# A change to a kernel

A Trainium2 kernel in raw Bass. Each change is traced through the code before it is run; then its result is given, and at the end why.

## The inputs

From the reference program:

~~~python
D_MODEL = 1024
BATCH = 1
SEQ = 1024
DEPTH = 1
ATT_HEADS = 16
ATT_HEAD_DIM = 64
KV_LATENT = 128
IDX_HEADS = 8
IDX_DIM = 64
TOPK_MAX = 256
Q_BLOCK = 128
REL_BUCKETS = 32
REL_MAX_DIST = 128
SSM_INNER = 2 * D_MODEL
SSM_HEAD_DIM = 64
SSM_HEADS = SSM_INNER // SSM_HEAD_DIM
SSM_GROUPS = 4
SSM_HEADS_PER_GROUP = SSM_HEADS // SSM_GROUPS
SSM_STATE = 128
SSM_CONV = 4
SSM_CHUNK = 128
SSM_XBC = SSM_INNER + 2 * SSM_GROUPS * SSM_STATE
FFN_DIM = 2816
FFN_CONV = 3
EPS = 1e-6
IN_SPLITS = (
    ATT_HEADS * ATT_HEAD_DIM,
    KV_LATENT,
    IDX_HEADS * IDX_DIM,
    IDX_DIM,
    IDX_HEADS,
    SSM_INNER,
    SSM_XBC,
    SSM_HEADS,
    D_MODEL,
    D_MODEL,
)
IN_COLS = sum(IN_SPLITS)
MEM_TOKENS = 256
ROPE_THETA = 10000.0
RMS_EPS = 1e-6
NEG_INF = -1e30
MLA_HEADS = 8
Q_LORA = 256
KV_LORA = 128
MLA_NOPE = 64
MLA_ROPE = 32
MLA_QK = MLA_NOPE + MLA_ROPE
MLA_V = 64
MLA_W = MLA_HEADS * MLA_V
DIFF_HEADS = 4
DIFF_D = 32
DIFF_V = 2 * DIFF_D
MEM_HEADS = 4
def setup_inputs(seed=0):
    out = dict(first_inputs(seed))
    for name, value in second_inputs(seed + 1).items():
        if name != "x":
            out[name + "_2"] = value
    return out
def setup_inputs(seed=0):
    import zlib
    import numpy as np
    out = dict(_drawn_inputs(seed))
    spreads = {}
    factors = {'kv_norm': 5.002,
     'conv_ssm_b': 6.474,
     'conv_ffn_b': 7.479,
     'norm_g_2': 8.0,
     'mla_q_norm_g_2': 8.0,
     'mla_kv_norm_g_2': 8.0,
     'mla_qn_g_2': 8.0,
     'mla_kn_g_2': 8.0,
     'diff_qn_g_2': 8.0,
     'diff_kn_g_2': 8.0,
     'diff_lambda_2': 3.97,
     'diff_subln_g_2': 8.0,
     'mem_norm_g_2': 8.0,
     'mem_qn_g_2': 8.0,
     'mem_kn_g_2': 8.0}
    for name, (base, spread) in spreads.items():
        noise = np.random.default_rng([zlib.crc32(name.encode()), seed]).standard_normal(out[name].shape)
        drawn = base * np.exp(spread * noise) if base else spread * noise
        out[name] = __import__('jax').numpy.asarray(drawn.astype(out[name].dtype))
    for name, factor in factors.items():
        out[name] = (out[name] * factor).astype(out[name].dtype)
    return out
~~~

## The kernel

This version passes the check below. Parts that the changes do not touch are left out, as marked.

~~~python
# ... lines 1 to 3 stand in the diff
import concourse.bass as bass
from concourse import mybir
F32 = mybir.dt.float32
BF16 = mybir.dt.bfloat16
I32 = mybir.dt.int32
F32R = mybir.dt.float32r
ALU = mybir.AluOpType
ACT = mybir.ActivationFunctionType
AX = mybir.AxisListType
P = 128
S = 1024
D = 1024
TT = S // P
# ... lines 17 to 29 left out
XT = (INNER + 2 * GROUPS * 128) // P
# ... lines 31 to 33 left out
MEMT = 256
MLAH, NOPE, ROPE, MQK = 8, 64, 32, 96
DH, DD = 8, 32
MEMH = 4
# ... lines 38 to 41 left out
Kf = 1024
# ... lines 43 to 53 left out
def hybrid_two_blocks(nc, t):
    ctx = ExitStack()
    with ctx:
        def sb(name, shape, dt=F32):
            return ctx.enter_context(nc.sbuf_tensor(name, shape, dt))
        def sem(name):
            return ctx.enter_context(nc.semaphore(name))
# ... lines 61 to 68 left out
        def at(off, *shape):
            o, n = int(off * Kf), int(np.prod(shape))
            v = arena[:, o:o + n]
            if len(shape) == 2:
                v = v.rearrange("p (a b) -> p a b", b=shape[1])
            if len(shape) == 3:
                v = v.rearrange("p (a b c) -> p a b c", b=shape[1], c=shape[2])
            return v
# ... lines 77 to 79 left out
        after = scan[:, 1, :]
        ones = scan[:, 2, :]
        strip = sb("strip", [P, S], BF16)
# ... lines 83 to 92 left out
        negmax = sb("negmax", [P, 4])
        rsum = sb("rsum", [P, 8])
        rinv = sb("rinv", [P, 8])
        lam = sb("lam", [P, 8])
        negmax4, rsum4, rinv4 = [[stat[:, 98 + 12 * m + 4 * n:102 + 12 * m + 4 * n] for n in range(3)] for m in range(3)]
# ... lines 98 to 123 left out
        filled = [sem(f"filled{b}") for b in range(8)]
        evacuated = [sem(f"evacuated{b}") for b in range(8)]
        used = [0] * 8
# ... lines 127 to 134 stand in the diff
            owner[b:b + n] = [(b, used[b])] * n
            tile_of[name] = (b, used[b], n)
            return psum_of(name)
        def psum_of(name):
            b, _, n = tile_of[name]
            return psum[:, b, :] if n == 1 else psum[:, b:b + n, :].rearrange("p a b -> p (a b)")
        def full(name):
            return filled[tile_of[name][0]]
        def completed(name):
            return filled[tile_of[name][0]], tile_of[name][1]
        def empty(name):
            return evacuated[tile_of[name][0]]
        def written(name):
            return evacuated[tile_of[name][0]], tile_of[name][1] + 1
        def vacated(name, k=0):
            b, count = before[name][k]
            return evacuated[b], count + 1
# ... lines 152 to 190 left out
        def w_cols(name, w, k0, kn, lo, n, gate=0, split=False):
            weight(name, [(kn, n, 0, n, w[:, k0:k0 + kn, lo:lo + n])], gate, split)
        def w_wide(name, w, kn, lo, n, gate=0, split=False):
# ... lines 194 to 212 left out
        PH_MERGE, PH_OUT2 = 4, 10
# ... lines 214 to 218 left out
        for half in range(2):
# ... lines 220 to 235 left out
        for c, (lo, n) in enumerate(IN2):
# ... lines 237 to 239 left out
        w_o2 = kp(t["w_out_2"][0])
        for c in range(2):
# ... lines 242 to 248 stand in the diff
        consts_made = sem("consts_made")
        squared = sem("squared")
# ... lines 251 to 254 left out
        exp_ready = sem("exp_ready")
        probs_ready = sem("probs_ready")
# ... lines 257 to 288 left out
        trig = sem("trig")
        w_small_in = sem("w_small_in")
# ... lines 291 to 297 stand in the diff
        out_done = sem("out_done")
        hT = at(0, KT, S)
# ... lines 300 to 364 left out
        memx, memT, memkv, kmT = (at(8, 2, D), at(10, KT, MEMT), at(40, 2, 512),
# ... lines 366 to 368 left out
        h3hi, h3lo = [[rounded(off + k) for k in range(KT)] for off in (0, 16)]
        hs3, junkG = at(38, 2, D), at(24, D)
        pA, pB, zT = at(8, TT, 416), at(24, TT, 1024), at(32, KT, S)
# ... lines 372 to 375 left out
        vM = at(12, TT, 512)
        qTm, kTm = at(0, MLAH, S), at(16, MLAH, S)
        cqT, ckv2T = at(41, 2, S), at(43, S)
# ... lines 379 to 386 stand in the diff
        stat_col, stat_n, stat_at = {}, {}, {}
        squared_n = {}
# ... lines 389 to 434 left out
        def bc(ap, n, axis=2):
            shape = list(ap.shape)
            return ap.unsqueeze(axis).broadcast_to(shape[:axis] + [n] + shape[axis:])
        block = ctx.enter_context(nc.Block())
        def chunks(n):
            return [(lo, min(n, lo + 512)) for lo in range(0, n, 512)]
        def unit(ph, i, nk, q, k, v, **more):
            return dict(ph=ph, i=i, nk=nk, q=q, k=k, v=v, **more)
        units1 = []
        for h in range(HEADS):
            for i in range(TT):
                r, j = 64 * (h % 2), h // 2
                units1.append(unit(
                    "a", i, i + 1, qstack[h % 2][:, i * P:(i + 1) * P],
# ... lines 449 to 486 stand in the diff
        summed_at1 = {n + PV_LAG1: n for n in sweeps1}
# ... lines 488 to 505 stand in the diff
            eng.drain()
            eng.sem_inc(phase_done, 1)
        @block.tensor
        def _(pe):
            def mm(out, lhsT, rhs, start=True, stop=True):
                return pe.matmul(out, lhsT, rhs, start=start, stop=stop)
# ... lines 512 to 519 stand in the diff
                last.then_inc(full(name), 1)
            def stationary_weights(name, wnames, xT, both=False):
                for wn in wnames:
                    pe.wait_ge(*loaded(wn))
                if both:
                    out2 = bank(name, 2)
                    pe.wait_ge(*vacated(name))
                    pe.wait_ge(*vacated(name, 1))
                for half in range(2):
                    if both:
                        out = out2[:, half * 512:half * 512 + 512]
                    else:
                        out = bank((*name, half))
                        pe.wait_ge(*vacated((*name, half)))
# ... lines 534 to 540 left out
                    if not both:
                        last.then_inc(full((*name, half)), 1)
                if both:
                    last.then_inc(full(name), 1)
# ... lines 545 to 550 left out
            def stationary_parts(name, wnames, xhigh, xlow, key=None, n0=0):
# ... lines 552 to 554 left out
                pe.wait_ge(*vacated(name))
                pe.wait_ge(*vacated(name, 1))
# ... lines 557 to 566 left out
                last.then_inc(full(name), 1)
# ... lines 568 to 570 left out
            def token_rows_parts(name, n, kn, xhigh, xlow, key=None):
                outs = [bank((*name, tt)) for tt in range(TT)]
                for tt in range(TT):
                    pe.wait_ge(*vacated((*name, tt)))
                for k in range(kn):
# ... lines 576 to 580 left out
                    for tt in range(TT):
                        here = slice(tt * P, (tt + 1) * P)
# ... lines 583 to 629 left out
            for i in range(2, TT):
                for h in range(IDXH):
                    r, nk = 64 * (h % 2), (i + 1) * P
# ... lines 633 to 802 left out
            for c in range(2):
# ... lines 804 to 806 left out
                for k in range(FT):
# ... lines 808 to 812 left out
                    for tt in range(TT):
                        here = slice(tt * P, (tt + 1) * P)
                        last = three(outs[tt], ah[:, here], al[:, here], wh[:, k % 2, :], wl[:, k % 2, :],
                                     k == 0, k == FT - 1)
                        if k == FT - 1:
                            last.then_inc(full(("dn", c, tt)), 1)
# ... lines 819 to 848 left out
            for tt in range(TT + 1):
                if tt < TT:
                    here = slice(tt * P, (tt + 1) * P)
                    out = bank(("uq", tt), 2)
                    pe.wait_ge(*vacated(("uq", tt)))
                    pe.wait_ge(*vacated(("uq", tt), 1))
# ... lines 855 to 857 left out
                    last.then_inc(full(("uq", tt)), 1)
                    out = bank(("ukv", tt), 2)
                    pe.wait_ge(*vacated(("ukv", tt)))
                    pe.wait_ge(*vacated(("ukv", tt), 1))
                    for lo, hi in chunks(D):
                        last = mm(out[:, lo:hi], ckv2T[:, here], wukv[:, lo:hi])
                    last.then_inc(full(("ukv", tt)), 1)
                if tt == 0:
                    continue
                for key, src, n in (("qTm", qtok, 2 * tt - 2), ("kTm", ktok, 2 * tt - 1)):
                    pe.wait_ge(heads_ready, 4 + n)
                    for half in range(2):
                        out = bank((key, tt - 1, half))
                        pe.wait_ge(*vacated((key, tt - 1, half)))
                        for m in range(4):
                            h = 4 * half + m
                            last = tr(out[0:MQK, m * P:(m + 1) * P], src[(tt - 1) % 2][:, h * MQK:(h + 1) * MQK])
# ... lines 875 to 926 stand in the diff
                token_rows_parts(("o2", c), 512, 8, y2hi, y2lo, "y2" if c == 0 else None)
        @block.sync
        def _(sp):
# ... lines 930 to 932 left out
            for name, m, r0, n in COLS:
                sp.dma_start(row_stage[r0:r0 + n, m, :], row_ap(name)).then_inc(consts_in, 16)
# ... lines 935 to 945 left out
            def relative_bias():
                sp.wait_ge(*written("bias"))
# ... lines 948 to 989 left out
        def _(pool):
            def power(*names):
                for name in names:
                    pool.wait_ge(mean_ready, stat_n[name])
                    v = stat_of(name)
                    pool.tensor_tensor(out=v, in0=v, in1=neghalf[:, 0:1].broadcast_to(list(v.shape)),
                                       op=ALU.pow).then_inc(rstd_ready, 1)
# ... lines 997 to 1040 left out
            for n in range(NG + 5):
                c, g = n // GROUPS, n % GROUPS
                if n < NG:
                    if n >= 2:
                        pool.wait_ge(*completed(("sg", (n - 2) // GROUPS, (n - 2) % GROUPS)))
                    pool.tensor_tensor(out=step[n % 2].rearrange("p (h l) -> p h l", l=P), in0=bc(tri[:, :], HPG, 1),
                                       in1=bc(adt[:, c, HPG * g:HPG * (g + 1)], P), op=ALU.mult).then_inc(step_made, 1)
# ... lines 1048 to 1085 left out
            for n in range(TT + 2):
                if n < TT:
                    power(("x3", n))
                if n >= 2:
                    power(("h3", n - 2))
            split_weights((("in2", 0), 6))
            split_weights(*[(("in2", 1), k) for k in range(0, 8, 2)])
            power("cc")
            split_weights(*[(("in2", 2), k) for k in range(0, 8, 2)])
            split_weights(*[("z2", j) for j in range(4)])
            power("dd")
            split_weights(*[("z2", j) for j in range(4, KT)])
            power("mqm")
            end_phase(pool)
            for tt in range(TT):
# ... lines 1101 to 1108 stand in the diff
            split_weights(*[(("o2", 1), k) for k in range(0, 8, 2)])
        @block.scalar
        def _(act):
            def copy(out, name, src=None, func=ACT.Copy, scale=1.0):
                act.wait_ge(*completed(name))
                src = psum_of(name) if src is None else src
                act.activation(out, src, func, scale=scale).then_inc(empty(name), 1)
            def high_part(out, src):
                return act.activation(out, src, ACT.Copy).then_inc(high_made, 1)
            def square_sum(name, src, junk, k=None):
                act.drain()
                ins = act.activation(junk, src, ACT.Square, accum_out=stat_of(name, k))
                return ins
            def scale_tile(name, key, src, buf, tt, first=False):
# ... lines 1123 to 1126 left out
                act.activation(buf[:, tt % 2, :], src, ACT.Copy, scale=r).then_inc(scaled, 1)
# ... lines 1128 to 1149 left out
            for i in range(2, TT):
                for h in range(IDXH):
                    if n >= 2:
                        act.wait_ge(relu_used, n - 1)
                    nk = (i + 1) * P
# ... lines 1155 to 1203 left out
            for s in range(STEPS1):
                if s in stacked_at1:
                    stack_highs(stacked_at1[s])
                if s < N1:
# ... lines 1208 to 1210 left out
                    act.activation(p, p, ACT.Exp, scale=-1.0, bias=negmax[:, s % 4:s % 4 + 1],
                                   accum_out=rsum[:, s % 8:s % 8 + 1]).then_inc(exp_ready, 1)
                if s in turned_at1:
# ... lines 1214 to 1217 left out
                    for grp in range(last_group(u) + 1):
# ... lines 1219 to 1221 left out
                        off = pT1_columns(u, 4 * grp) + (u["i"] % 4) * P / Kf
                        copy(at(off, 4, step_)[:, 0:m, 0:P], name,
                             psum_of(name)[:, 0:m * P].rearrange("p (a b) -> p a b", b=P))
                if s - 1 in summed_at1:
                    u = units1[summed_at1[s - 1]]
                    name, h = sweep_of(u), u["h"]
                    here = slice(512 * (u["i"] // 4), 512 * (u["i"] // 4) + 512)
# ... lines 1229 to 1391 left out
            for x in (0, 1, 2, 3, 6, 7):
                for half in range(2):
                    name = ("dT", x, half)
                    scale = -DD ** -0.5 if x < 2 else 1.0 if x < 4 else -64 ** -0.5
# ... lines 1396 to 1403 left out
            for tt in range(TT + 1):
                if tt < TT:
                    if tt >= 2:
                        act.wait_ge(*completed(("qTm", tt - 2, 1)))
# ... lines 1408 to 1412 left out
                    if tt >= 2:
                        act.wait_ge(*completed(("kTm", tt - 2, 1)))
# ... lines 1415 to 1417 left out
                    act.activation(vM[:, tt, :].rearrange("p (h c) -> p h c", c=64), src[:, :, 64:128], ACT.Copy)
                    act.activation(kh[:, :, 64:96], bc(pA[:, tt, 384:416], MLAH, 1), ACT.Copy)
# ... lines 1420 to 1422 left out
                if tt == 0:
                    continue
                for n, (key, dst) in enumerate((("qTm", qTm), ("kTm", kTm))):
                    for half in range(2):
                        name = (key, tt - 1, half)
                        copy(dst[0:MQK, 4 * half:4 * half + 4, (tt - 1) * P:tt * P], name,
                             psum_of(name)[0:MQK, :].rearrange("p (a b) -> p a b", b=P), scale=head_gain[0:MQK, n:n + 1])
# ... lines 1430 to 1472 stand in the diff
            act.dma_start(xo.rearrange("p a n -> p (a n)"), x3_d).then_inc(back_in[3], 16)
            for k in range(KT):
                high_part(y2hi[k], zT[:, k, :])
        @block.vector
        def _(dve):
            def tt_(out, a, b, op):
                return dve.tensor_tensor(out=out, in0=a, in1=b, op=op)
            def stt(out, a, scalar, b, op0, op1):
                return dve.scalar_tensor_tensor(out=out, in0=a, scalar=scalar, in1=b, op0=op0, op1=op1)
            def mean(name, n):
                v = stat_of(name)
                dve.tensor_scalar(v, v, 1.0 / n, EPS, ALU.mult, ALU.add).then_inc(mean_ready, 1)
            def heads(ap, n):
                return ap.rearrange("p (h c) -> p h c", h=n)
            def with_gain(key, dst, m, col, tiles):
                for tt in tiles:
                    for half in range(2):
# ... lines 1490 to 1492 left out
                        tt_(dst[:, 4 * half:4 * half + 4, tt * P:(tt + 1) * P], src, bc(g, P), ALU.mult).then_inc(empty((key, tt, half)), 1)
# ... lines 1494 to 1496 left out
            for b in range(8):
                dve.sem_inc(evacuated[b], 1)
            dve.wait_ge(*completed("cols"))
            src = psum_of("cols")
            for m, r in enumerate(COL_ROWS):
                ins = dve.tensor_copy(cols[:, m, 0:r], src[:, m * P:m * P + r])
            ins.then_inc(empty("cols"), 1)
            dve.wait_ge(*completed("bias"))
            dve.tensor_copy(bias_row[0:HEADS, :], psum_of("bias")[0:HEADS, 0:384]).then_inc(empty("bias"), 1)
# ... lines 1506 to 1519 left out
            tt_(c_lat, c_lat, bc(stat_of("ckv"), LAT), ALU.mult).then_inc(heads_ready, 1)
            n = 0
            for i in range(2, TT):
                nk = (i + 1) * P
# ... lines 1524 to 1819 left out
            for n in range(2):
                dve.tensor_tensor_reduce(out=dsq[:, 32 * n:32 * n + 32], in0=lamv[:, 2 * n, :], in1=lamv[:, 2 * n + 1, :],
                                         scale=1.0, scalar=0.0, op0=ALU.mult, op1=ALU.add, accum_out=lam[:, n:n + 1])
            dve.drain()
            dve.sem_inc(angle, 1)
            for k in range(2, FT):
                hi, lo = act_parts[1][k % 2]
# ... lines 1827 to 1910 left out
            for tt in range(TT):
                q = heads(pB[:, tt, 768:1024], 4)
                ins = tt_(q, q, bc(r_mqn, 4, 1), ALU.mult)
            ins.then_inc(heads_ready, 1)
            dve.drain()
            end_phase(dve)
            def head_squares(tt):
                for n, (key, name, w) in enumerate((("mq", ("uq", tt), MQK), ("mk", ("ukv", tt), 128))):
                    squares = psum_of(name)[:, 0:MLAH * w].rearrange("p (h c) -> p h c", c=w)[:, :, 0:MQK]
                    dve.wait_ge(sq_made, 2 * tt + n + 1)
                    dve.reduce_sum(stat_of((key, tt)), squares, axis=AX.X).then_inc(empty(name), 1)
# ... lines 1922 to 1924 left out
            for tt in range(TT):
                sides = (("mq", qtok[tt % 2], r_qn), ("mk", ktok[tt % 2], r_kn))
                for key, x, gain in sides:
                    xh = heads(x, MLAH)
                    dve.wait_ge(*rooted((key, tt)))
                    tt_(xh, xh, bc(stat_of((key, tt)), MQK), ALU.mult)
                    dve.drain()
                    tt_(xh[:, :, NOPE:MQK], xh[:, :, NOPE:MQK], bc(gain[:, NOPE:MQK], MLAH, 1), ALU.mult)
                    dve.drain()
                    rotate(xh[:, :, 64:96].rearrange("p h (a c) -> p h a c", a=2), tt, MLAH, htmp).then_inc(heads_ready, 1)
                    dve.drain()
                if tt < TT - 1:
                    head_squares(tt + 1)
# ... lines 1938 to 1993 stand in the diff
                    if s == pair_end[j] + 3:
                        dve.wait_ge(*completed(("ss", j)))
# ... lines 1996 to 2006 stand in the diff
                            stt(odT[:, j, here], psum_of(name), sub_gain, odT[:, j, here],
                                ALU.mult, ALU.mult).then_inc(empty(name), 1)
                            dve.drain()
                            tt_(zT[:, 4 + j, here], zT[:, 4 + j, here], odT[:, j, here], ALU.mult)
            end_phase(dve)
            dve.wait_ge(phase_done, 4 * 10)
            for k in range(KT):
                low_part(("y2", k), y2lo[k], zT[:, k, :], y2hi[k])
            dve.wait_ge(back_in[3], 16)
# ... lines 2016 to 2035 left out
~~~

## The check

Each version is built for the chip and then run in the instruction-level simulator with its race detector on. The run must end, and the outputs must be finite and agree with the reference within bounds. A version can fail by a data race, a semaphore race, a deadlock, NaN or inf, wrong values, a read of memory that it has not written, or a refusal by the build. The simulator fills memory that was never written with NaN and refuses most reads of bytes that still belong to an earlier tile.

## Change 1, to the kernel above

~~~diff
--- before.py
+++ after.py
@@ -1,3 +1,4 @@
+import itertools
 import math
 from contextlib import ExitStack
 import numpy as np
@@ -127,8 +128,8 @@
         owner = [(b, 0) for b in range(8)]
         turn = [0]
         tile_of, before = {}, {}
-        def bank(name, n=1):
-            b = turn[0] if turn[0] + n <= 8 else 0
+        def bank(name, n=1, place=None):
+            b = place if place is not None else turn[0] if turn[0] + n <= 8 else 0
             turn[0] = (b + n) % 8
             before[name] = owner[b:b + n]
             used[b] += 1
@@ -242,7 +243,7 @@
             for k in range(0, 8, 2):
                 first = c == 0 and k < 4
                 weight((("o2", c), k), [(2, 512, 0, 512, w_o2[:, k:k + 2, 512 * c:512 * c + 512])],
-                       ("PV", "m", MLAH - 1, 1) if first else PH_OUT2, True, k if first else None)
+                       ("PV", "m", MLAH // 2 - 1, 3) if first else PH_OUT2, True, k if first else None)
         x_in = [sem(f"x_in{i}") for i in range(TT)]
         consts_in = sem("consts_in")
         rows_in = sem("rows_in")
@@ -291,7 +292,12 @@
         heads_ready = sem("heads_ready")
         sq_ready = sem("sq_ready")
         sq_made = sem("sq_made")
-        maximum4 = sem("maximum4")
+        maximum2 = sem("maximum2")
+        exp2_ready = sem("exp2_ready")
+        sums2_ready = sem("sums2_ready")
+        second_scaled = sem("second_scaled")
+        probs2_ready = sem("probs2_ready")
+        probs4_ready = sem("probs4_ready")
         stack_high = sem("stack_high")
         stack_ready = sem("stack_ready")
         uk_doubled = sem("uk_doubled")
@@ -379,8 +385,8 @@
         wuq, wukv = at(44, 2, 768), at(45.5, D)
         qtok, ktok = [at(46.5, 768), at(48, 768)], [at(47.25, 768), at(11.25, 768)]
         htmp = at(48.75, 256)
-        probs2 = [at(off, S) for off in (47, 48, 8, 9, 10, 11)] + [at(off, S) for off in range(8)]
-        pT2 = [at(41, 4, 512), at(43, 8, 512)]
+        probs2 = [[at(off, S) for off in offs] for offs in ((8, 9), (10, 11), (0, 1), (2, 3), (4, 5), (6, 7))]
+        pT2 = [[41 + 1.5 * m for m in range(2)], [44 + 2 * m for m in range(2)]]
         odT, odsq, rs_wide = at(16, 2, S), at(18, 2, S), at(20, 2, TT, P)
         xo = at(24, TT, D)
         y2hi, y2lo = [[rounded(off + k) for k in range(KT)] for off in (0, 32)]
@@ -449,38 +455,36 @@
                     lambda lo, hi, h=h: (kshi[h % 2][:, lo:hi], kslo[h % 2][:, lo:hi]),
                     lambda b, j=j: v[:, j, b * P:(b + 1) * P], h=h,
                     mask=strip[:, (7 - i) * P:S] if i < 2 else negmask[:, score_off[i]:score_off[i] + (i + 1) * P]))
-        N1, N_MLA = len(units1), MLAH * TT
-        subs2 = []
-        for h in range(MLAH):
+        N1 = len(units1)
+        units2 = []
+        for j in range(MLAH // 2):
             for i in range(TT):
-                subs2.append(unit(
-                    "m", i, i + 1, qTm[0:MQK, h, i * P:(i + 1) * P],
-                    lambda lo, hi, h=h: kTm[0:MQK, h, lo:hi],
-                    lambda b, h=h: vM[:, b, (h // 2) * P:(h // 2 + 1) * P], h=h, mask=strip[:, (7 - i) * P:S]))
-        for h in range(DH // 2):
+                units2.append(dict(
+                    ph="m", j=j, i=i, nk=i + 1, lanes=(0, 1), sums=True,
+                    q=[qTm[0:MQK, 2 * j + m, i * P:(i + 1) * P] for m in range(2)],
+                    k=lambda m, lo, hi, j=j: kTm[0:MQK, 2 * j + m, lo:hi],
+                    v=lambda m, b, j=j: vM[:, b, (2 * j + m) * 64:(2 * j + m) * 64 + 64]))
+        N_MLA = len(units2)
+        for j in range(DH // 4):
             for i in range(TT):
-                for m in (2 * h, 2 * h + 1):
-                    r, j = 32 * (m % 4), m // 4
-                    subs2.append(unit(
-                        "d", i, i + 1, pB[r:r + 32, i, j * P:(j + 1) * P],
-                        lambda lo, hi, r=r, j=j: pB[r:r + 32, lo // P:hi // P, 256 + j * P:256 + (j + 1) * P],
-                        lambda b, h=h: pB[:, b, 512 + (h // 2) * P:512 + (h // 2 + 1) * P], h=h, m=m,
-                        mask=strip[:, (7 - i) * P:S]))
-        for h in range(MEMH):
-            for i in (3, 7):
-                r, j = 64 * (h % 2), h // 2
-                subs2.append(unit(
-                    "e", i, 2 * 4, [pB[r:r + 64, i - 3 + n, 768 + j * P:768 + (j + 1) * P] for n in range(4)],
-                    kmT[r:r + 64, j, :],
-                    lambda b, h=h: memkv[:, b, 256 + (h // 2) * P:256 + (h // 2 + 1) * P], h=h, four=len(subs2) % 3))
-        def first_map(u):
-            return u["ph"] == "d" and u["m"] % 2 == 0
+                for h in (2 * j, 2 * j + 1):
+                    units2.append(dict(
+                        ph="d", j=j, i=i, nk=i + 1, h=h, lanes=(h % 2,), sums=h % 2 == 1,
+                        q=[pB[64 * (h % 2) + 32 * m:64 * (h % 2) + 32 * m + 32, i, j * P:(j + 1) * P] for m in range(2)],
+                        k=lambda m, lo, hi, h=h, j=j: pB[64 * (h % 2) + 32 * m:64 * (h % 2) + 32 * m + 32, lo // P:hi // P,
+                                                         256 + j * P:256 + (j + 1) * P],
+                        v=lambda m, b, j=j: pB[:, b, 512 + (2 * j + m) * 64:512 + (2 * j + m) * 64 + 64]))
+        N_DIFF = len(units2)
+        for j in range(MEMH // 2):
+            for i in range(1, TT, 2):
+                units2.append(dict(
+                    ph="e", j=j, i=i, nk=2, lanes=(0, 1), sums=True,
+                    q=[[pB[64 * m:64 * m + 64, i - 1 + n, 768 + j * P:768 + (j + 1) * P] for n in range(2)] for m in range(2)],
+                    k=[kmT[64 * m:64 * m + 64, j, :] for m in range(2)],
+                    v=lambda m, b, j=j: memkv[:, b, 256 + (2 * j + m) * 64:256 + (2 * j + m) * 64 + 64]))
+        N2 = len(units2)
         def sweep_of(u):
             return "PV", u["ph"], u["h"], u["i"] // 4
-        blocks2 = [n for n, u in enumerate(subs2) if not first_map(u)]
-        subs4 = [n for n, u in enumerate(subs2) if u["ph"] == "e"]
-        sweeps2 = [n for n in blocks2 if subs2[n]["i"] % 4 == 3]
-        T_LAG, PV_LAG = 5, 7
         sweeps1 = [n for n, u in enumerate(units1) if u["i"] % 4 == 3]
         T_LAG1, PV_LAG1 = 4, 6
         turned_at1 = {n + T_LAG1: n for n in range(N1)}
@@ -488,18 +492,34 @@
         STEPS1 = N1 + PV_LAG1 + 1
         stacked_at1 = {TT * h + 2: h + 1 for h in range(HEADS - 1)}
         split_at1 = {16 * j + 15 + PV_LAG1 + 10: j for j in range(KT - 1)}
-        def probs_slot(n):
-            return n % 6 if n < N_MLA else 6 + (n - N_MLA) % 8
-        def held_by(s):
-            return s - 6 if 6 <= s < N_MLA else s - 8 if s >= N_MLA + 8 else None
-        def sweep_before(n):
-            done = [m for m in sweeps2 if m < n and subs2[m]["i"] // 4 == subs2[n]["i"] // 4]
-            return sweep_of(subs2[done[-1]]) if done else None
-        turned_at = {n + T_LAG: n for n in blocks2}
-        summed_at = {n + PV_LAG: n for n in sweeps2}
-        STEPS2 = len(subs2) + PV_LAG + 2
-        pair_end = {j: max(n for n in sweeps2 if subs2[n]["ph"] == "d" and subs2[n]["h"] == 2 * j + 1) + PV_LAG + 1
+        def lag2(n):
+            return 2 if n < N_MLA else 3
+        turned_at = {n + lag2(n): n for n in range(N2)}
+        summed_at = {n + lag2(n) + 1: n for n, u in enumerate(units2) if u["i"] % 2 and u["sums"]}
+        pair_end = {j: max(s for s, n in summed_at.items() if units2[n]["ph"] == "d" and units2[n]["j"] == j) + 1
                     for j in range(2)}
+        STEPS2 = max(N2 + lag2(N2 - 1) + 3, pair_end[1] + 8)
+        def summed(n):
+            u = units2[n]
+            return "PV", u["ph"], u["j"], u["i"] // 2
+        def same_area(n):
+            u = units2[n]
+            done = [m for m in summed_at.values() if m < n and summed(m) != summed(n)
+                    and units2[m]["i"] // 2 % 2 == u["i"] // 2 % 2]
+            return summed(max(done)) if done else None
+        def probs_of(n):
+            return probs2[n % 2 if n < N_MLA else 2 + n % 4]
+        def held_by(n):
+            m = n - 2 if n < N_MLA else n - 4
+            return m if m >= 0 and (n < N_MLA) == (m < N_MLA) else None
+        def pT2_at(u, m, b):
+            return pT2[u["i"] // 2 % 2][m] + b * 256 / Kf
+        def scores2_bank(n):
+            return (0, 4) if units2[n]["nk"] > 4 else (2 * (n % 2), 2)
+        def scores2_of(n):
+            return psum_of(("S2", n)).rearrange("p (m k) -> p m k", m=2)
+        maxima = list(itertools.accumulate(1 if u["ph"] == "e" else 2 for u in units2))
+        turned_probs = list(itertools.accumulate(len(u["lanes"]) for u in units2[:N_DIFF]))
         def last_group(u):
             return (u["nk"] - 1) // 4
         def end_phase(eng):
@@ -512,8 +532,8 @@
             def tr(out, src):
                 n = src.shape[0]
                 return pe.transpose(out, src, ident[0:n, 0:n])
-            def four(name, blocks):
-                out = bank(name)
+            def four(name, blocks, place=None):
+                out = bank(name, 1, place)
                 pe.wait_ge(*vacated(name))
                 for n, src in enumerate(blocks):
                     last = tr(out[:, n * P:(n + 1) * P], src)
@@ -875,52 +895,69 @@
                         last.then_inc(full((key, tt - 1, half)), 1)
             end_phase(pe)
             pe.wait_ge(phase_done, 4 * 9)
+            def scores2(n):
+                u, name = units2[n], ("S2", n)
+                place, banks = scores2_bank(n)
+                bank(name, banks, place)
+                for k in range(banks):
+                    pe.wait_ge(*vacated(name, k))
+                out = scores2_of(n)
+                if u["ph"] == "e":
+                    for k in range(2):
+                        for m in range(2):
+                            last = mm(out[:, m, k * MEMT:(k + 1) * MEMT], u["q"][m][k], u["k"][m])
+                else:
+                    for lo, hi in chunks(u["nk"] * P):
+                        for m in range(2):
+                            last = mm(out[:, m, lo:hi], u["q"][m], u["k"](m, lo, hi))
+                last.then_inc(full(name), 1)
+            turns = 0
             for s in range(STEPS2):
-                if s < len(subs2):
-                    u, name = subs2[s], ("S", N1 + s)
-                    out = bank(name, 1 if u["nk"] <= 4 else 2)
-                    pe.wait_ge(*vacated(name))
-                    pe.wait_ge(*vacated(name, -1))
-                    if u["ph"] == "e":
-                        for n, q in enumerate(u["q"]):
-                            last = mm(out[:, n * MEMT:(n + 1) * MEMT], q, u["k"])
-                    else:
-                        for lo, hi in chunks(u["nk"] * P):
-                            last = mm(out[:, lo:hi], u["q"], u["k"](lo, hi))
-                    last.then_inc(full(name), 1)
+                if s < N_MLA:
+                    scores2(s)
                 if s in turned_at:
                     n = turned_at[s]
-                    u = subs2[n]
-                    probs = probs2[probs_slot(n)]
-                    pe.wait_ge(probs_ready, N1 + blocks2.index(n) + 1)
-                    for grp in range(last_group(u) + 1):
-                        spots = [2 * m + grp for m in range(4)] if u["ph"] == "e" else range(4 * grp, min(4 * grp + 4, u["nk"]))
-                        four(("T", N1 + n, grp), [probs[:, b * P:(b + 1) * P] for b in spots])
+                    u = units2[n]
+                    for m in u["lanes"]:
+                        probs = probs_of(n)[m if u["ph"] != "d" else 1]
+                        if u["ph"] == "e":
+                            pe.wait_ge(probs4_ready, 2 * (n - N_DIFF) + m + 1)
+                            four(("T2", n, m, 0), [probs[:, (2 * k + b) * P:(2 * k + b + 1) * P] for b in range(2) for k in range(2)],
+                                 4 + turns % 3)
+                            turns += 1
+                            continue
+                        pe.wait_ge(probs2_ready, turned_probs[n] - len(u["lanes"]) + u["lanes"].index(m) + 1)
+                        for grp in range(last_group(u) + 1):
+                            four(("T2", n, m, grp), [probs[:, b * P:(b + 1) * P] for b in range(4 * grp, min(4 * grp + 4, u["nk"]))],
+                                 4 + turns % 3)
+                            turns += 1
                 if s in summed_at:
                     n = summed_at[s]
-                    u, name = subs2[n], sweep_of(subs2[n])
-                    first = 4 * (u["i"] // 4)
-                    pT = pT2[u["i"] // 4]
-                    pe.wait_ge(*written(("T", N1 + n, last_group(u))))
-                    out = bank(name)
+                    u, name = units2[n], summed(n)
+                    pe.wait_ge(*written(("T2", n, 1, last_group(u))))
+                    out = bank(name, 1, 7)
                     pe.wait_ge(*vacated(name))
-                    keys = 2 if u["ph"] == "e" else u["nk"]
-                    for b in range(keys):
-                        lo = max(0, b - first) * P if u["ph"] != "e" else 0
-                        last = mm(out[:, lo:512], u["v"](b), pT[:, b, lo:512], b == 0, b == keys - 1)
+                    for b in range(u["nk"]):
+                        lo = P if b == u["i"] and u["ph"] != "e" else 0
+                        for m in range(2):
+                            last = mm(out[64 * m:64 * m + 64, lo:256], u["v"](m, b), at(pT2_at(u, m, b) + lo / Kf, 256 - lo),
+                                      b == 0, b == u["nk"] - 1)
                     last.then_inc(full(name), 1)
+                if N_MLA <= s < N2:
+                    scores2(s)
                 for j in range(2):
                     if s == pair_end[j] + 2:
                         pe.wait_ge(sub_squared, j + 1)
-                        out = bank(("ss", j))
+                        out = bank(("ss", j), 1, 7)
                         pe.wait_ge(*vacated(("ss", j)))
                         for tt in range(TT):
                             last = mm(out[:, 2 * tt:2 * tt + 2], odsq[:, j, tt * P:(tt + 1) * P], head_pair)
                         last.then_inc(full(("ss", j)), 1)
-                    if s == pair_end[j] + 8:
+                    if s == pair_end[j] + 6:
                         pe.wait_ge(sub_spread, j + 1)
                         for half in range(2):
-                            four(("sr", j, half), [rs_wide[:, j, 4 * half + n, :] for n in range(4)])
+                            four(("sr", j, half), [rs_wide[:, j, 4 * half + n, :] for n in range(4)], 4 + turns % 3)
+                            turns += 1
             end_phase(pe)
             pe.wait_ge(phase_done, 4 * 10)
             for c in range(2):
@@ -1101,8 +1138,22 @@
                 power(("mq", tt), ("mk", tt))
             end_phase(pool)
             pool.wait_ge(phase_done, 4 * 9)
+            for n in range(N_MLA, N2):
+                if n == N_MLA + 24:
+                    power(("sub", 0))
+                u, c = units2[n], 2 * n
+                pool.wait_ge(sums2_ready, n + 1)
+                if u["ph"] == "d":
+                    p1 = probs_of(n)[1][:, 0:u["nk"] * P]
+                    pool.tensor_scalar(p1, p1, rinv[:, c % 8 + 1:c % 8 + 2], lam[:, 4:5], ALU.mult, ALU.mult).then_inc(second_scaled, 1)
+                else:
+                    for m in range(2):
+                        for k in range(2):
+                            p = probs_of(n)[m][:, k * MEMT:(k + 1) * MEMT]
+                            ins = pool.tensor_scalar(p, p, rinv4[n % 3][:, 2 * m + k:2 * m + k + 1], None, ALU.mult)
+                        ins.then_inc(probs4_ready, 1)
+            power(("sub", 1))
             split_weights(*[(("o2", 0), k) for k in (0, 2)])
-            power(("sub", 0), ("sub", 1))
             end_phase(pool)
             pool.wait_ge(phase_done, 4 * 10)
             split_weights(*[(("o2", 0), k) for k in (4, 6)])
@@ -1430,43 +1481,51 @@
             end_phase(act)
             act.wait_ge(phase_done, 4 * 9)
             for s in range(STEPS2):
-                if s < len(subs2):
-                    u, g = subs2[s], N1 + s
-                    p = probs2[probs_slot(s)][:, 0:u["nk"] * P]
-                    if u["ph"] == "e":
-                        act.wait_ge(maximum4, subs4.index(s) + 1)
-                        held = held_by(s)
-                        if not first_map(subs2[held]):
-                            act.wait_ge(*completed(("T", N1 + held, last_group(subs2[held]))))
-                        for n in range(4):
-                            ins = act.activation(p[:, n * MEMT:(n + 1) * MEMT], psum_of(("S", g))[:, n * MEMT:(n + 1) * MEMT],
-                                                 ACT.Exp, scale=-1.0, bias=negmax4[u["four"]][:, n:n + 1],
-                                                 accum_out=rsum4[u["four"]][:, n:n + 1])
-                        act.drain()
-                        act.sem_inc(empty(("S", g)), 1)
-                        act.sem_inc(exp_ready, 1)
-                    else:
-                        act.wait_ge(*written(("S", g)))
-                        act.activation(p, p, ACT.Exp, scale=-1.0, bias=negmax[:, s % 4:s % 4 + 1],
-                                       accum_out=rsum[:, s % 8:s % 8 + 1]).then_inc(exp_ready, 1)
                 if s in turned_at:
                     n = turned_at[s]
-                    u = subs2[n]
-                    pT = pT2[u["i"] // 4]
-                    if (u["i"] % 4 == 0 or u["ph"] == "e") and sweep_before(n) is not None:
-                        act.wait_ge(*completed(sweep_before(n)))
-                    here = slice((u["i"] % 4) * P, (u["i"] % 4 + 1) * P)
-                    for grp in range(last_group(u) + 1):
-                        name = ("T", N1 + n, grp)
-                        if u["ph"] == "e":
-                            copy(pT[:, grp, :], name)
-                            continue
-                        m = min(4, u["nk"] - 4 * grp)
-                        copy(pT[:, 4 * grp:4 * grp + m, here], name,
-                             psum_of(name)[:, 0:m * P].rearrange("p (a b) -> p a b", b=P))
+                    u = units2[n]
+                    if same_area(n) is not None:
+                        act.wait_ge(*completed(same_area(n)))
+                    here = slice((u["i"] % 2) * P, (u["i"] % 2 + 1) * P)
+                    for m in u["lanes"]:
+                        for grp in range(last_group(u) + 1):
+                            name = ("T2", n, m, grp)
+                            if u["ph"] == "e":
+                                copy(at(pT2_at(u, m, 0), 512), name)
+                                continue
+                            w = min(4, u["nk"] - 4 * grp)
+                            copy(at(pT2_at(u, m, 4 * grp), 4, 256)[:, 0:w, here], name,
+                                 psum_of(name)[:, 0:w * P].rearrange("p (a b) -> p a b", b=P))
+                if s < N2:
+                    u = units2[s]
+                    if u["ph"] == "e":
+                        act.wait_ge(maximum2, maxima[s])
+                        for m in range(2):
+                            held = held_by(s)
+                            if m in units2[held]["lanes"] or m == 1:
+                                act.wait_ge(*completed(("T2", held, m if m in units2[held]["lanes"] else 0, last_group(units2[held]))))
+                            for k in range(2):
+                                c = 2 * m + k
+                                ins = act.activation(probs_of(s)[m][:, k * MEMT:(k + 1) * MEMT],
+                                                     scores2_of(s)[:, m, k * MEMT:(k + 1) * MEMT], ACT.Exp, scale=-1.0,
+                                                     bias=negmax4[s % 3][:, c:c + 1], accum_out=rsum4[s % 3][:, c:c + 1])
+                        ins.then_inc(exp2_ready, 1)
+                        act.drain()
+                        act.sem_inc(empty(("S2", s)), 1)
+                    else:
+                        for m in range(2):
+                            c = 2 * s + m
+                            if m == 0:
+                                act.wait_ge(maximum2, maxima[s] - 1)
+                            else:
+                                act.wait_ge(*written(("S2", s)))
+                            p = probs_of(s)[m][:, 0:u["nk"] * P]
+                            ins = act.activation(p, p, ACT.Exp, scale=-1.0, bias=negmax[:, c % 4:c % 4 + 1],
+                                                 accum_out=rsum[:, c % 8:c % 8 + 1])
+                        ins.then_inc(exp2_ready, 1)
                 for j in range(2):
-                    if s == pair_end[j] + 1:
-                        act.wait_ge(*written(("PV", "d", 2 * j + 1, 1)))
+                    if s == pair_end[j]:
+                        act.wait_ge(*written(("PV", "d", j, 3)))
                         act.activation(odsq[:, j, :], odT[:, j, :], ACT.Square).then_inc(sub_squared, 1)
             end_phase(act)
             act.wait_ge(phase_done, 4 * 10)
@@ -1938,56 +1997,53 @@
             end_phase(dve)
             dve.wait_ge(phase_done, 4 * 9)
             for s in range(STEPS2):
-                if s < len(subs2):
-                    u, name = subs2[s], ("S", N1 + s)
+                if 1 <= s <= N2:
+                    n = s - 1
+                    u, c = units2[n], 2 * n
+                    dve.wait_ge(exp2_ready, n + 1)
+                    if u["ph"] == "e":
+                        dve.reciprocal(rinv4[n % 3], rsum4[n % 3]).then_inc(sums2_ready, 1)
+                    else:
+                        dve.reciprocal(rinv[:, c % 8:c % 8 + 2], rsum[:, c % 8:c % 8 + 2]).then_inc(sums2_ready, 1)
+                    if u["ph"] == "m":
+                        dve.drain()
+                        for m in range(2):
+                            p = probs_of(n)[m][:, 0:u["nk"] * P]
+                            dve.tensor_scalar(p, p, rinv[:, (c + m) % 8:(c + m) % 8 + 1], None, ALU.mult).then_inc(probs2_ready, 1)
+                if s < N2:
+                    u, name = units2[s], ("S2", s)
                     w = u["nk"] * P
                     dve.wait_ge(*completed(name))
-                    held = held_by(s)
                     if u["ph"] == "e":
-                        dve.tensor_reduce(negmax4[u["four"]], psum_of(name).rearrange("p (a b) -> p a b", b=MEMT),
-                                          axis=AX.X, op=ALU.min).then_inc(maximum4, 1)
+                        dve.tensor_reduce(negmax4[s % 3], psum_of(name).rearrange("p (a b) -> p a b", b=MEMT),
+                                          axis=AX.X, op=ALU.min).then_inc(maximum2, 1)
                     else:
-                        if held is not None and not first_map(subs2[held]):
-                            dve.wait_ge(*completed(("T", N1 + held, last_group(subs2[held]))))
-                        dve.tensor_tensor_reduce(
-                            out=probs2[probs_slot(s)][:, 0:w], in0=psum_of(name)[:, 0:w], in1=u["mask"], scale=1.0, scalar=3e38,
-                            op0=ALU.add, op1=ALU.min, accum_out=negmax[:, s % 4:s % 4 + 1]).then_inc(empty(name), 1)
-                n = s - 2
-                if n in blocks2 and subs2[n]["ph"] == "e":
-                    p = probs2[probs_slot(n)].rearrange("p (a b) -> p a b", b=MEMT)
-                    r4 = rinv4[subs2[n]["four"]]
-                    dve.wait_ge(exp_ready, N1 + n + 1)
-                    dve.reciprocal(r4, rsum4[subs2[n]["four"]])
-                    dve.drain()
-                    tt_(p, p, bc(r4, MEMT), ALU.mult).then_inc(probs_ready, 1)
-                elif n in blocks2:
-                    u = subs2[n]
-                    w = u["nk"] * P
-                    p = probs2[probs_slot(n)][:, 0:w]
-                    r = rinv[:, n % 8:n % 8 + 1]
-                    dve.wait_ge(exp_ready, N1 + n + 1)
-                    if u["ph"] != "d":
-                        dve.reciprocal(r, rsum[:, n % 8:n % 8 + 1])
-                        dve.drain()
-                        dve.tensor_scalar(p, p, r, None, ALU.mult).then_inc(probs_ready, 1)
+                        held = held_by(s)
+                        for m in range(2):
+                            c = 2 * s + m
+                            if held is not None and (u["ph"] == "m" or m == 1):
+                                lane = m if u["ph"] == "m" else units2[held]["lanes"][0]
+                                dve.wait_ge(*completed(("T2", held, lane, last_group(units2[held]))))
+                            ins = dve.tensor_tensor_reduce(
+                                out=probs_of(s)[m][:, 0:w], in0=scores2_of(s)[:, m, 0:w], in1=strip[:, (7 - u["i"]) * P:S],
+                                scale=1.0, scalar=3e38, op0=ALU.add, op1=ALU.min, accum_out=negmax[:, c % 4:c % 4 + 1])
+                            ins.then_inc(maximum2 if m == 0 else empty(name), 1)
+                if 2 <= s <= N2 + 1 and units2[s - 2]["ph"] == "d":
+                    n = s - 2
+                    u, c = units2[n], 2 * n
+                    p0, p1 = [p[:, 0:u["nk"] * P] for p in probs_of(n)]
+                    dve.wait_ge(second_scaled, n - N_MLA + 1)
+                    stt(p1, p0, rinv[:, c % 8:c % 8 + 1], p1, ALU.mult, ALU.add).then_inc(probs2_ready, 1)
+                if s - 1 in summed_at:
+                    u = units2[summed_at[s - 1]]
+                    name = summed(summed_at[s - 1])
+                    here = slice(256 * (u["i"] // 2), 256 * (u["i"] // 2) + 256)
+                    dve.wait_ge(*completed(name))
+                    o = psum_of(name)[:, 0:256]
+                    if u["ph"] == "d":
+                        dve.tensor_copy(odT[:, u["j"], here], o).then_inc(empty(name), 1)
                     else:
-                        p0, r0 = probs2[probs_slot(n - 1)][:, 0:w], rinv[:, n % 8 - 1:n % 8]
-                        dve.reciprocal(rinv[:, n % 8 - 1:n % 8 + 1], rsum[:, n % 8 - 1:n % 8 + 1])
-                        dve.drain()
-                        dve.tensor_scalar(p, p, r, lam[:, 4:5], ALU.mult, ALU.mult)
-                        dve.drain()
-                        stt(p, p0, r0, p, ALU.mult, ALU.add).then_inc(probs_ready, 1)
-                if s - 1 in summed_at:
-                    u = subs2[summed_at[s - 1]]
-                    name, h = sweep_of(u), u["h"]
-                    here = slice(512 * (u["i"] // 4), 512 * (u["i"] // 4) + 512)
-                    half = slice(64 * (h % 2), 64 * (h % 2) + 64)
-                    dve.wait_ge(*completed(name))
-                    o = psum_of(name)[half, :]
-                    if u["ph"] == "d":
-                        dve.tensor_copy(odT[half, h // 2, here], o).then_inc(empty(name), 1)
-                    else:
-                        z = zT[half, h // 2 + (6 if u["ph"] == "e" else 0), here]
+                        z = zT[:, u["j"] + (6 if u["ph"] == "e" else 0), here]
                         tt_(z, o, z, ALU.mult).then_inc(empty(name), 1)
                 for j in range(2):
                     sums = stat_of(("sub", j))
@@ -1996,11 +2052,11 @@
                         dve.tensor_copy(sums, psum_of(("ss", j))[:, 0:2 * TT]).then_inc(empty(("ss", j)), 1)
                         dve.drain()
                         mean(("sub", j), 64)
-                    if s == pair_end[j] + 6:
+                    if s == pair_end[j] + 5:
                         dve.wait_ge(*rooted(("sub", j)))
                         dve.tensor_copy(rs_wide[:, j, :, :].rearrange("p a (h c) -> p (a h) c", c=64),
                                         bc(sums, 64)).then_inc(sub_spread, 1)
-                    if s == pair_end[j] + 9:
+                    if s == pair_end[j] + 7:
                         for half in range(2):
                             name, here = ("sr", j, half), slice(512 * half, 512 * half + 512)
                             dve.wait_ge(*completed(name))
~~~

### Trace

1. Hunks in the diff's order.
- Import of `itertools`.
- `bank` takes `place`, forcing the PSUM bank.
- The gate of `("o2", c)` weights is renamed to `("PV","m",MLAH//2-1,3)`.
- `maximum4` goes; `maximum2`, `exp2_ready`, `sums2_ready`, `second_scaled`, `probs2_ready` and `probs4_ready` arrive.
- `probs2` becomes six pairs of 1K buffers; `pT2` becomes offsets from 41 to 48.
- `units2` replaces `subs2`, two lanes of scores per unit; lags, `held_by`, bank choice and the counts `maxima` and `turned_probs` are new or redefined.
- `four` takes a place. PE's phase-10 loop is rewritten: S2 on banks 0-3, or banks 0-3 whole when nk>4; T2 on 4-6; PV and ss on 7.
- Pool gains the scaling loop and moves `power`.
- ACT and DVE phase-10 loops are rewritten.

2. Arena layout. `pT2` area 0 is 41 and 42.5, each 1.5K, i.e. six blocks of 256. Area 0 serves i//2 = 0 and 2, so nk is at most 6. Area 1 is 44 and 46, 2K each, eight blocks, for nk up to 8. The last group of area 1, lane 1 is `at(47, 4, 256)`, ending at 48, below the 48.75 where `htmp` starts. A four-block view from 43.5 crosses into 44, but `[:, 0:w]` with w=2 keeps it at 44. `memkv` ends at 41. `probs2` 8 to 11 lie clear of `vM` at 12, and 0 to 7 replace `qTm` only from n=32 on. Could DVE overwrite `qTm` while PE reads it? DVE waits `completed(("S2", 32))`, which follows every `qTm` matmul in program order, and the Trainium skill's page on TensorE says matmuls complete in program order. This closes.

3. Units and operands. For "m" lane m is head 2j+m, 96 rows of `qTm`. For "d", rows 64*(h%2)+32*m agree with the old r=32*(m%4), where the old m was 2h or 2h+1. Two row tiles of scores write `out[:, m, ...]`: with two banks each lane is 512 wide, one bank; with four, two banks per lane. So within a unit different row tiles land in different banks, and the warning on row tiles in one bank is respected there. PV writes `out[64 * m:64 * m + 64, lo:256]`, lanes in different quadrants, so each lane's `start` clears only its own quadrants. The diagonal block uses lo=128 for odd i, and b==0 covers all 256 columns. Values look consistent.

4. PE at s=0 and s=1. `scores2(0)`: nk=1, `scores2_bank` gives (0, 2), waits `vacated` for banks 0 and 1 through `before[name]`, fills `full`. `scores2(1)`: banks 2 and 3. Neither needs ACT's phase-10 output. At s=2, `scores2(2)` takes banks 0 and 1 again and waits until unit 0's `empty` is given; then `turned_at[2]` = 0 waits `probs2_ready` >= 1.

5. ACT's wait against DVE's increment. The count is `maxima = list(itertools.accumulate(1 if u["ph"] == "e" else 2 for u in units2))`, so maxima[0]=2, maxima[1]=4, maxima[2]=6. ACT, for lane 0 of an "m" or "d" unit, does `act.wait_ge(maximum2, maxima[s] - 1)`: 1 at s=0, 3 at s=1, 5 at s=2. The question is whether DVE raises `maximum2` twice a unit.

6. DVE's line is `ins.then_inc(maximum2 if m == 0 else empty(name), 1)`. It stands inside `for m in range(2)`. With m=0 it raises `maximum2` by 1; with m=1 it raises `empty(name)` instead. So one unit gives one increment, not two. The only other increment is in the "e" branch, which is 64 units later (n>=64). The name is created by this diff, so no omitted line of the old code can raise it.

7. Running it.
- DVE s=0: `n` loop skipped, unit 0: maximum2=1, `empty(("S2",0))` raised.
- ACT s=0: wait 1 is met, lane 0 exp; lane 1 waits `written(("S2",0))`, met; `exp2_ready`=1.
- DVE s=1: waits exp2_ready>=1, met; reciprocal, drain, two scalings, probs2_ready=2; then unit 1: maximum2=2, `empty(("S2",1))` raised.
- ACT s=1: no `turned_at` for 1; lane 0 waits maximum2>=3 while it holds 2.
- DVE s=2: n=1, `dve.wait_ge(exp2_ready, n + 1)` needs 2, which only ACT's s=1 gives. This wait precedes unit 2's reduction, the instruction that would bring maximum2 to 3.
ACT waits on DVE and DVE on ACT; neither wait can be met by any other engine. It is a certain cycle.

8. Could an increment from the lane-1 route count for it? `empty(name)` is `evacuated[b]`, another semaphore. The "e" branch's single increment matches its weight of 1 in `maxima`, so only the "m"/"d" weight of 2 disagrees. The mismatch stands.

9. Remaining places, briefly. `turned_probs` adds len(lanes): two for "m", one for "d"; DVE raises `probs2_ready` twice for "m", once for "d": agrees. `probs4_ready` gets two per "e" unit and PE waits 2*(n-N_DIFF)+m+1: agrees. `sums2_ready` gets one a unit and Pool waits n+1: agrees. Pool's new `tensor_scalar` reads and writes SBUF only, with `[P, 1]` scalars of one dtype: legal. `power(("sub", 0))` at n=56 depends on the DVE order at `pair_end`; it is not reached.

10. Is anything met before s=1 of this phase? Earlier phases change only by the bank rotation's state after phase 10 and the renamed weight gate, whose tile is entered by `summed` for j=3, i//2=3. The omitted gate code is not printed. No operand seen is illegal for its engine, so the build appears to get through. The forecast is a hang in phase 10 at the second unit: ACT at `maximum2` >= 3, DVE at `exp2_ready` >= 2, on every schedule.

Verdict before the run: it deadlocks (chance of passing: 3 in 100).

### Result

The version deadlocked.

~~~text
DeadlockException: Deadlock detected!
simulate(): machine quiescent with 31 timeline(s) still parked — deadlock:
  core 0 I-13621: parked on SemWait { wait: SyncWait { sync_type: semaphore, id: 197, ant_name: Some("probs2_ready"), wait_mode: sem_ge_imm, wait_value: Some(3), wait_reg: None }, receive_overhead_ns: 12 }
  core 0 I-16080: parked on SemWait { wait: SyncWait { sync_type: semaphore, id: 107, ant_name: Some("filled7"), wait_mode: sem_ge_imm, wait_value: Some(97), wait_reg: None }, receive_overhead_ns: 0 }
  core 0 I-17279: parked on SemWait { wait: SyncWait { sync_type: semaphore, id: 195, ant_name: Some("sums2_ready"), wait_mode: sem_ge_imm, wait_value: Some(33), wait_reg: None }, receive_overhead_ns: 35 }
[cut]
~~~

## Trying a fix

Steps 5 to 8 found it: `probs2_ready` 3 and Pool's `sums2_ready` 33 starve behind it. ACT must count one `maximum2` per unit. Also, late `scores2(s)` lets PE wait on bank 7 at s=55 for DVE, itself awaiting S2 55; scores go first.

~~~diff
--- before.py
+++ after.py
@@ -519,5 +519,5 @@
         def scores2_of(n):
             return psum_of(("S2", n)).rearrange("p (m k) -> p m k", m=2)
-        maxima = list(itertools.accumulate(1 if u["ph"] == "e" else 2 for u in units2))
+        maxima = list(range(1, N2 + 1))
         turned_probs = list(itertools.accumulate(len(u["lanes"]) for u in units2[:N_DIFF]))
         def last_group(u):
@@ -914,5 +914,5 @@
             turns = 0
             for s in range(STEPS2):
-                if s < N_MLA:
+                if s < N2:
                     scores2(s)
                 if s in turned_at:
@@ -944,6 +944,4 @@
                                       b == 0, b == u["nk"] - 1)
                     last.then_inc(full(name), 1)
-                if N_MLA <= s < N2:
-                    scores2(s)
                 for j in range(2):
                     if s == pair_end[j] + 2:
@@ -1517,5 +1515,5 @@
                             c = 2 * s + m
                             if m == 0:
-                                act.wait_ge(maximum2, maxima[s] - 1)
+                                act.wait_ge(maximum2, maxima[s])
                             else:
                                 act.wait_ge(*written(("S2", s)))
~~~

ACT now waits s+1, which DVE reaches in step s before it waits for that exp. Scores first also clears the bank 7 cycles at s=55 and s=68, and the T2 bank that ("sr", 0, 0) holds at s=59. The scores' banks depend only on earlier steps, so the move adds no cycle found. The remaining risk is a race or wrong value that the hang hid in the rewritten phase. Chance of passing: 77 in 100.

The patched version deadlocked.

~~~text
DeadlockException: Deadlock detected!
simulate(): machine quiescent with 48 timeline(s) still parked — deadlock:
  core 0 I-15073: parked on DeviceAcquire { device: Engine { engine: PE, component: WAIT_STAGE }, role: OTHER, parts: DeviceParts { mask: 65535, mode: 0 } }
  core 0 I-15073: parked on SemWait { wait: SyncWait { sync_type: semaphore, id: 115, ant_name: Some("evacuated7"), wait_mode: sem_ge_imm, wait_value: Some(110), wait_reg: None }, receive_overhead_ns: 29 }
  core 0 I-15074: parked on DeviceAcquire { device: Engine { engine: PE, component: WAIT_STAGE }, role: OTHER, parts: DeviceParts { mask: 65535, mode: 0 } }
  core 0 I-15075: parked on DeviceAcquire { device: Engine { engine: PE, component: WAIT_STAGE }, role: OTHER, parts: DeviceParts { mask: 65535, mode: 0 } }
[cut]
~~~

### A second try, on top of the first

The first fault is gone, and the try fell short: it left a second use of bank 7. Printed PE order gives evacuated7 110 to `("ss", 1)`: "m" sweeps end at 97 (the first message's filled7), "d" j=0 at 101, `("ss", 0)` is 102, "d" j=1 ends at 106, and units 64, 65 and 66 take 107 to 109. `pair_end[1]` is 68, so at s=70 `("ss", 1)` needs unit 66's tile evacuated. DVE does that at s=71, behind its wait for ("S2", 71), which PE issues after that `("ss", 1)`. A repair must give `("ss", j)` a bank already freed without S2 71. The T2 rotation supplies one: its third last tile was copied by ACT. The message is cut after PE's lines.

~~~diff
--- before.py
+++ after.py
@@ -947,5 +947,6 @@
                     if s == pair_end[j] + 2:
                         pe.wait_ge(sub_squared, j + 1)
-                        out = bank(("ss", j), 1, 7)
+                        out = bank(("ss", j), 1, 4 + turns % 3)
+                        turns += 1
                         pe.wait_ge(*vacated(("ss", j)))
                         for tt in range(TT):
~~~

At s=70 the rotation's bank last held ("T2", 66, 1, 0), copied by ACT at s=69, so PE reaches ("S2", 71). DVE empties ("ss", 1) at s=71, before PE reuses the bank at s=72; ("ss", 0) and both "sr" pairs recount without a cycle. New risk is the shifted T2 rotation; a race or wrong value that the hangs hid weighs more. Chance of passing: 80 in 100.

The patched version passed the check.

The pass confirms that the patched version ends without race or wrong value; it was not run on a chip. The patch cures both faults. It gives up the change's placing of `scores2(s)` behind the turning and PV work for s from 32 on, and ("ss", j) now shares banks 4 to 6 with T2 instead of bank 7. The first try's run had the move of the scores without the new bank. No run had the new bank without that move. The second try's "must" is stricter than the fault asks: an order in which PE issues the scores of unit 71 before ("ss", 1) would end the s=70 cycle too. No further place to mend shows.

## Why change 1 failed

The rule comes from the code: a wait must ask for no more increments than can precede it. The table's weight of 2 for "m" and "d" units broke it. Before the change, ACT waited in these units for `written(("S", g))`, which asks for one increment a tile, and DVE gave one.

A second rule was broken too: whoever empties a bank must not first wait for work that PE queues behind that bank's next use. The change pinned the PV tiles and ("ss", j) to bank 7 and put `scores2(s)` late in PE's step, while DVE empties bank 7 after waiting for the same step's scores. At s=55 PE's PV thus needs ("ss", 0) emptied, and DVE waits for S2 of unit 55 first. Moving the scores forward ends that cycle, but at s=70 ("ss", 1) still came before the scores of unit 71. Another bank for ("ss", j) ends this one.

A chip would hang too: the Trainium skill's page on debugging hangs names unsatisfiable semaphore waits as a cause.

The trace in hindsight. Steps 5 to 7 decided the verdict, and they hold. Step 10 misplaces one thing: the bank rotation's state after phase 10 can touch only the work that follows, not earlier phases.

Step 9 left `power(("sub", 0))` open as "depends on the DVE order at `pair_end`". The trace did not follow that order and so missed bank 7 cycles, among them those at s=55, s=68 and s=70, and the one at s=59 over the T2 bank that ("sr", 0, 0) holds; the first run could not show them, because it hung before. The patched version lacks them: PE issues a step's scores before its T2 and PV tiles, and ("ss", j) has left bank 7. Step 10 also left the unprinted gate code open. The parked `filled7` >= 97 is likely that gate, since counting back from the second message gives 97 to the PV tile that it names.

To carry over. When a change introduces a counted semaphore with a precomputed table of wait values, compare the table's weight per unit with the increments each branch really makes, over the first two trips. When several results share one pinned PSUM bank, check too, for every use of it up to the last step, whether the engine that empties it first waits for work queued behind the bank's next use.
